# A change to a kernel

A Trainium2 kernel in Tile for eight cores. Each change is traced through the code before it is run; then its result is given, and at the end why.

## The inputs

From the reference program:

~~~python
D_MODEL = 1024
BATCH = 1
SEQ = 1024
DEPTH = 1
HEAD_DIM = 64
MLA_HEADS = 8
MLA_Q_RANK = 256
MLA_KV_RANK = 128
MLA_NOPE_DIM = 64
MLA_ROPE_DIM = 32
MLA_V_DIM = HEAD_DIM
ROPE_THETA = 10000.0
DIL_HEADS = 8
DIL_PAIRS = ((128, 1), (512, 4), (2048, 16))
DIL_BLOCK = 128
DIL_WIDTH = DIL_HEADS * HEAD_DIM
MLA_WIDTH = MLA_HEADS * MLA_V_DIM
MIX_WIDTH = MLA_WIDTH + DIL_WIDTH
IN_SPLITS = (MLA_Q_RANK, MLA_KV_RANK, MLA_ROPE_DIM, DIL_WIDTH, DIL_WIDTH, DIL_WIDTH)
IN_WIDTH = sum(IN_SPLITS)
D_FF = 2816
CONV_WIDTH = 3
Q_BLOCK = 128
DN_ALPHA = (2.0 * DEPTH) ** 0.25
DN_BETA = (8.0 * DEPTH) ** -0.25
LN_EPS = 1e-5
RMS_EPS = 1e-6
kernel_name = "hybrid_mla_dilated_swa_convffn_deepnorm"
_drawn_inputs = setup_float32
def setup_float32(seed: int = 0) -> dict:
    key = jax.random.key(0)
    ks = jax.random.split(key, 17)
    f32 = jnp.float32
    x = jax.random.normal(ks[0], (BATCH, SEQ, D_MODEL), f32)
    col_scale = jnp.concatenate([jnp.ones((IN_WIDTH - DIL_WIDTH,), f32),
                                 jnp.full((DIL_WIDTH,), DN_BETA, f32)])
    w_in = jax.random.normal(ks[1], (D_MODEL, IN_WIDTH), f32) * D_MODEL ** -0.5 * col_scale
    g_cq = 1.0 + 0.02 * jax.random.normal(ks[2], (MLA_Q_RANK,), f32)
    g_ckv = 1.0 + 0.02 * jax.random.normal(ks[3], (MLA_KV_RANK,), f32)
    w_uq = jax.random.normal(ks[4], (MLA_Q_RANK, MLA_HEADS, MLA_NOPE_DIM + MLA_ROPE_DIM), f32) * MLA_Q_RANK ** -0.5
    w_uk = jax.random.normal(ks[5], (MLA_KV_RANK, MLA_HEADS, MLA_NOPE_DIM), f32) * MLA_KV_RANK ** -0.5
    w_uv = jax.random.normal(ks[6], (MLA_KV_RANK, MLA_HEADS, MLA_V_DIM), f32) * MLA_KV_RANK ** -0.5 * DN_BETA
    w_o = jax.random.normal(ks[7], (MIX_WIDTH, D_MODEL), f32) * MIX_WIDTH ** -0.5 * DN_BETA
    ln1_g = 1.0 + 0.02 * jax.random.normal(ks[8], (D_MODEL,), f32)
    ln1_b = 0.02 * jax.random.normal(ks[9], (D_MODEL,), f32)
    w_up = jax.random.normal(ks[10], (D_MODEL, 2 * D_FF), f32) * D_MODEL ** -0.5 * DN_BETA
    conv_w = jax.random.normal(ks[11], (CONV_WIDTH, 2 * D_FF), f32) * CONV_WIDTH ** -0.5
    conv_b = 0.01 * jax.random.normal(ks[12], (2 * D_FF,), f32)
    w_down = jax.random.normal(ks[13], (D_FF, D_MODEL), f32) * D_FF ** -0.5 * DN_BETA
    ln2_g = 1.0 + 0.02 * jax.random.normal(ks[14], (D_MODEL,), f32)
    ln2_b = 0.02 * jax.random.normal(ks[15], (D_MODEL,), f32)
    return {"x": x, "w_in": w_in, "g_cq": g_cq, "g_ckv": g_ckv, "w_uq": w_uq,
            "w_uk": w_uk, "w_uv": w_uv, "w_o": w_o, "ln1_g": ln1_g, "ln1_b": ln1_b,
            "w_up": w_up, "conv_w": conv_w, "conv_b": conv_b, "w_down": w_down,
            "ln2_g": ln2_g, "ln2_b": ln2_b}
def setup_float32(seed=0):
    import zlib
    import numpy as np
    out = dict(_drawn_inputs(seed))
    spreads = {}
    factors = {'g_cq': 8.0,
     'g_ckv': 8.0,
     'ln1_g': 8.418,
     'ln1_b': 8.096,
     'conv_b': 27.479,
     'ln2_g': 23.723,
     'ln2_b': 23.681}
    for name, (base, spread) in spreads.items():
        noise = np.random.default_rng([zlib.crc32(name.encode()), seed]).standard_normal(out[name].shape)
        drawn = base * np.exp(spread * noise) if base else spread * noise
        out[name] = __import__('jax').numpy.asarray(drawn.astype(out[name].dtype))
    for name, factor in factors.items():
        out[name] = (out[name] * factor).astype(out[name].dtype)
    return out
def setup_inputs():
    return {k: jnp.asarray(v).astype(jnp.bfloat16) for k, v in setup_float32(0).items()}
~~~

## The kernel

This version passes the check below. Lines that stand in the diff are not repeated here, as marked.

~~~python
import math
from contextlib import ExitStack
import numpy as np
from concourse import bass, mybir
AX = ("core_a", "core_b", "hbm")
S = 1024
D = 1024
# ... lines 8 to 13 stand in the diff
BF = mybir.dt.bfloat16
F16 = mybir.dt.float16
F32 = mybir.dt.float32
ACT = mybir.ActivationFunctionType
ALU = mybir.AluOpType
AXL = mybir.AxisListType
def input_shard_spec():
    return {
        "w_uq": (None, AX, None),
        "w_uk": (None, AX, None),
        "w_uv": (None, AX, None),
    }
def _tables():
    q = np.arange(128)[:, None]
    k = np.arange(128)[None, :]
    t1 = np.zeros((8, 128, 8, 128), np.float32)
    for dlt in range(8):
        d = 128 * dlt + q - k
        c = ((d >= 0) & (d <= 128)).astype(np.float32)
        c += (d >= 0) & (d % 4 == 0) & (d <= 512)
        c += (d >= 0) & (d % 16 == 0)
        lc = np.where(c > 0, np.log(np.maximum(c, 1.0)), NEG)
        for h in range(8):
            t1[h, :, 7 - dlt, :] = np.where(c > 0, lc - 2.0 ** -(h + 1) * d, NEG)
    t2 = t1[:, :, ::-1, :].transpose(0, 3, 2, 1)
    tri = np.where(q >= k, 0.0, NEG)
    eye = np.eye(128)
    con = np.concatenate([eye, tri, tri.T], 1).astype(np.float16)
    fr = 10000.0 ** (-np.arange(16) / 16.0)
# ... lines 43 to 49 stand in the diff
            sel[p, 2 * (p - 1) + e, e] = 1.0
    return (
        np.ascontiguousarray(t1.reshape(8, 128, 1024)).astype(np.float16),
        np.ascontiguousarray(t2.reshape(8, 128, 1024)).astype(np.float16),
        con,
        cs,
        rp,
        sel,
    )
def kernel(tc, ins, outs):
    nc = tc.nc
    out = outs[0]
    x = ins["x"]
    w_in = ins["w_in"]
    t1n, t2n, conn, csn, rpn, seln = _tables()
    t1d = nc.inline_tensor(t1n, name="t1tab")
    t2d = nc.inline_tensor(t2n, name="t2tab")
    cond = nc.inline_tensor(conn, name="contab")
    csd = nc.inline_tensor(csn, name="cstab")
    rpd = nc.inline_tensor(rpn, name="rptab")
    seld = nc.inline_tensor(seln, name="seltab")
    with ExitStack() as top:
        cp = top.enter_context(tc.sbuf_pool(name="cp", bufs=1))
        wp = top.enter_context(tc.sbuf_pool(name="wp", bufs=1))
        pid = nc.sync.partition_id()
        gpid = nc.gpsimd.partition_id()
        xo = cp.tile([128, D], BF, name="xo")
        nc.sync.dma_start(out=xo[:], in_=x[0, bass.ds(pid * 128, 128), :])
        con = cp.tile([128, 384], F16, name="con")
        nc.scalar.dma_start(out=con[:], in_=cond[:, :])
        ident = con[:, 0:128]
        triS = con[:, 128:256]
        triT = con[:, 256:384]
        identb = cp.tile([128, 128], BF, name="identb")
# ... lines 84 to 89 stand in the diff
            ps = att.enter_context(tc.psum_pool(name="ps", bufs=1))
            def ps_big():
                return ps.tile([128, 1024], F32, name="big", tag="big", bufs=2)
            def ps_st(dt=F32, n=512):
                return ps.tile([128, n], dt, name="st", tag="st", bufs=2)
            def ps_o():
                return ps.tile([128, 512], F32, name="o", tag="o", bufs=1)
# ... lines 97 to 110 stand in the diff
                    out=wd[:, :, s, :],
                    in_=w_in[:, bass.ds(pid * 64 + (416 + 512 * s), 64)].rearrange("(k p) n -> p k n", p=128),
                )
            t1 = ap.tile([128, 1024], F16, name="t1")
# ... lines 115 to 133 stand in the diff
            nc.gpsimd.dma_start(out=wq[:, :, 96:112], in_=uq[:, :, 80:96])
            nc.gpsimd.dma_start(out=wq[:, :, 112:128], in_=uq[:, :, 64:80])
# ... lines 136 to 177 stand in the diff
            junk = ap.tile([128, 256], F32, name="junk")
            ss = ap.tile([128, 2], F32, name="ss")
            nc.scalar.activation(junk[:, 0:256], pc[:, 0:256], ACT.Square, scale=1.0 / 16.0, accum_out=ss[:, 0:1])
            nc.scalar.activation(
                junk[:, 0:128], pc[:, 256:384], ACT.Square, scale=1.0 / math.sqrt(128.0), accum_out=ss[:, 1:2]
            )
            rs = ap.tile([128, 2], F32, name="rs")
            nc.gpsimd.tensor_scalar_add(rs[:], ss[:], 1e-6)
            nc.gpsimd.tensor_tensor(rs[:], rs[:], mh[:], op=ALU.pow)
            cn = ap.tile([128, 512], F16, name="cn")
            nc.gpsimd.memset(cn[:, 384:512], 0.0)
            nc.scalar.mul(cn[:, 0:256], pc[:, 0:256], rs[:, 0:1])
            nc.vector.tensor_scalar_mul(cn[:, 256:384], pc[:, 256:384], rs[:, 1:2])
            krt = ap.tile([128, 4, 16], F32, name="krt")
            x1_, x2_ = pc[:, 384:400], pc[:, 400:416]
            co, si = cs[:, 0:16], cs[:, 16:32]
            nc.vector.tensor_tensor(krt[:, 0, :], x1_, co, op=ALU.mult)
            nc.vector.tensor_tensor(krt[:, 1, :], x2_, si, op=ALU.mult)
            nc.vector.tensor_tensor(krt[:, 2, :], x1_, si, op=ALU.mult)
            nc.vector.tensor_tensor(krt[:, 3, :], x2_, co, op=ALU.mult)
            nc.vector.tensor_tensor(cn[:, 448:464], krt[:, 0, :], krt[:, 1, :], op=ALU.subtract)
            nc.vector.tensor_tensor(cn[:, 464:480], krt[:, 2, :], krt[:, 3, :], op=ALU.add)
            pct = ps_o().bitcast(F16) if False else ps.tile([128, 512], F16, name="pct", tag="o", bufs=1)
            for k in range(4):
                nc.tensor.transpose(pct[:, 128 * k : 128 * k + 128], cn[:, 128 * k : 128 * k + 128], ident)
            cT = ap.tile([128, 512], F16, name="cT")
            for k in range(3):
# ... lines 205 to 217 stand in the diff
            QM = ap.tile([128, S], F16, name="QM")
            KM = ap.tile([128, S], F16, name="KM")
            VM = ap.tile([128, 8, 65], F16, name="VM")
            nc.gpsimd.memset(QD[64:65, :], 0.0)
            nc.gpsimd.memset(KD[64:65, :], 1.0)
            nc.gpsimd.memset(KM[96:97, :], 1.0)
            nc.gpsimd.memset(VD[:, :, 64:65], 1.0)
            nc.gpsimd.memset(VM[:, :, 64:65], 1.0)
            wqk = wd[:, :, 0:2, :].rearrange("p k s n -> p k (s n)")
            for hf in range(2):
# ... lines 228 to 234 stand in the diff
            pv = ps_o()
            for i in range(8):
# ... lines 237 to 243 stand in the diff
                    )
            nc.scalar.copy(VD[:, :, 0:64], pv[:].rearrange("p (i e) -> p i e", i=8))
            oT = cp.tile([128, 8, 128], F16, name="oT")
            oc = ap.tile([128, 8, 128], F16, name="oc")
            negm = ap.tile([128, 16], F16, name="negm")
            mx = ap.tile([128, 8], F32, name="mx")
            jk = ap.tile([128, 1024], F16, name="jk")
            def phase1(QT, KT, kr, i, dil):
                n = 128 * (i + 1)
                sps = ps_big()
                for c0 in range(0, n, 512):
                    c1 = min(n, c0 + 512)
                    last = c1 == n
                    nc.tensor.matmul(
                        sps[:, c0:c1], QT[0:kr, 128 * i : 128 * i + 128], KT[0:kr, c0:c1],
                        start=True, stop=(dil or not last),
                    )
                if dil:
                    nc.vector.tensor_tensor_reduce(
                        out=jk[:, 0:n], in0=sps[:, 0:n], in1=t1[:, 1024 - n : 1024], scale=1.0, scalar=-60000.0,
                        op0=ALU.add, op1=ALU.max, accum_out=mx[:, i : i + 1],
                    )
                    nm = negm[:, i : i + 1]
                    nc.vector.tensor_scalar_mul(nm, mx[:, i : i + 1], -1.0)
                else:
                    nc.tensor.matmul(sps[:, n - 128 : n], ident, triS, start=False, stop=True)
                    nm = negm[:, 8 + i : 9 + i]
                    nc.vector.tensor_reduce(nm, sps[:, 0:n], axis=AXL.X, op=ALU.max, negate=True)
                pm = ps_m()
                nc.tensor.matmul(pm[:], nm.broadcast_to([128, 128]), ident, start=True, stop=True)
                r = 64 if dil else 96
                nc.scalar.copy(QT[r : r + 1, 128 * i : 128 * i + 128], pm[r : r + 1, :])
            def phase2(QT, KT, V1, kr, hf, dil):
                ops = ps_o()
                ov = ops[:, 0:260].rearrange("p (i e) -> p i e", e=65)
                nj = 4 * hf + 4
                for j in range(nj):
                    q0 = max(512 * hf, 128 * j)
                    n = 512 * hf + 512 - q0
                    stp = ps_st()
                    diag = q0 == 128 * j
                    nc.tensor.matmul(
                        stp[:, 0:n], KT[0:kr, 128 * j : 128 * j + 128], QT[0:kr, q0 : q0 + n],
                        start=True, stop=not (dil or diag),
                    )
                    if dil:
                        d0 = q0 - 128 * j
                        nc.tensor.matmul(stp[:, 0:n], ident, t2[:, d0 : d0 + n], start=False, stop=True)
                    elif diag:
                        nc.tensor.matmul(stp[:, 0:128], ident, triT, start=False, stop=True)
                    p = pt.tile([128, 512], F16, name="p")
                    nc.scalar.activation(p[:, 0:n], stp[:, 0:n], ACT.Exp)
                    for i in range(q0 // 128, 4 * hf + 4):
                        c = 128 * i - q0
                        nc.tensor.matmul(
                            ov[:, i - 4 * hf, :], p[:, c : c + 128], V1[:, j, :], start=(j == 0 and i == 4 * hf), stop=(j == nj - 1)
                        )
                rz = pt.tile([128, 4, 1], F32, name="rz", bufs=2)
                nc.vector.reciprocal(rz[:], ov[:, :, 64:65])
                a = 64 if dil else 0
                nc.vector.tensor_tensor(
                    oc[:, 4 * hf : 4 * hf + 4, a : a + 64], ov[:, :, 0:64], rz[:].broadcast_to([128, 4, 64]), op=ALU.mult
                )
                if not dil:
                    tp = ps_st(F16, 512)
# ... lines 309 to 318 stand in the diff
                for k in range(2):
                    nc.tensor.matmul(
                        pq[:], wq[:, k, :], cg[:, 4 * hf : 4 * hf + 4, 128 * k : 128 * k + 128],
                        start=(k == 0), stop=(k == 1),
                    )
                nc.scalar.mul(QM[0:64, sl], pq[0:64, :], SCALE)
                ra = pt.tile([128, 512], F32, name="ra", bufs=1)
                rb = pt.tile([128, 512], F32, name="rb", bufs=1)
                nc.vector.tensor_tensor(ra[64:96, :], pq[64:96, :], rp[64:96, sl], op=ALU.mult)
                nc.vector.tensor_tensor(rb[64:96, :], pq[96:128, :], rp[96:128, sl], op=ALU.mult)
                nc.vector.tensor_tensor(QM[64:96, sl], ra[64:96, :], rb[64:96, :], op=ALU.add)
                pk = ps_st()
                nc.tensor.matmul(pk[:], wkv[:], cg[:, 4 * hf : 4 * hf + 4, 256:384], start=True, stop=True)
                nc.scalar.copy(KM[0:64, sl], pk[0:64, :])
                nc.gpsimd.tensor_copy(
                    KM[64:96, sl].rearrange("p (r t) -> p r t", r=4), cg[64:96, 4 * hf : 4 * hf + 4, 384:512]
                )
            pv2 = ps_o()
            for i in range(8):
                nc.tensor.matmul(
# ... lines 339 to 355 stand in the diff
            mix = ps_big()
            for n in range(2):
                for k in range(8):
                    nc.tensor.matmul(
                        mix[:, 512 * n : 512 * n + 512], mT[:, k, :], wo[:, k, 512 * n : 512 * n + 512],
                        start=(k == 0), stop=(k == 7),
                    )
            r1 = cp.tile([128, D], F32, name="r1")
            st1 = cp.tile([128, 2, 6], F32, name="st1")
            for n in range(2):
                sl = slice(512 * n, 512 * n + 512)
                nc.vector.scalar_tensor_tensor(
                    r1[:, sl], xo[:, sl], ALPHA, mix[:, sl], op0=ALU.mult, op1=ALU.add
                )
                nc.vector.bn_stats(st1[:, n, :], r1[:, sl])
        with ExitStack() as ffn:
# ... lines 372 to 399 stand in the diff
                )
                cc.wait_inc(recv, inc, acquire=[hg[:]])
            x1T = fp.tile([128, 8, 130], BF, name="x1T")
            for k in range(8):
                pst = ps.tile([128, 128], BF, name="tp", tag="u", bufs=6)
                nc.tensor.transpose(pst[:], xn[:, 128 * k : 128 * k + 128], identb[:])
                gk, bk = par2[:, 3 + k : 4 + k], par2[:, 11 + k : 12 + k]
                if k % 2:
                    nc.scalar.activation(x1T[:, k, 2:130], pst[:], ACT.Identity, scale=gk, bias=bk)
                else:
                    nc.vector.tensor_scalar(x1T[:, k, 2:130], pst[:], gk, bk, op0=ALU.mult, op1=ALU.add)
# ... lines 411 to 443 stand in the diff
                    nc.scalar.activation(
                        y[:, s, :], u[:, s, 2:130], ACT.Identity,
                        scale=par1[:, 2, ct : ct + 1], bias=par1[:, 3, ct : ct + 1],
                    )
                    for t in (1, 0):
                        nc.vector.scalar_tensor_tensor(
                            y[:, s, :], u[:, s, t : t + 128], par1[:, t, ct : ct + 1], y[:, s, :],
                            op0=ALU.mult, op1=ALU.add,
                        )
# ... lines 453 to 483 stand in the diff
            nc.sync.dma_start(out=out[0, :, :].rearrange("(r p) n -> p r n", p=128), in_=ya[:])
~~~

## The check

Each version is built for the chip and then run in the instruction-level simulator with its race detector on. The run must end, and the outputs must be finite and agree with the reference within bounds. A version can fail by a data race, a semaphore race, a deadlock, NaN or inf, wrong values, a read of memory that it has not written, or a refusal by the build. The simulator fills memory that was never written with NaN and refuses most reads of bytes that still belong to an earlier tile. Tile gives a tile its slot at its first write; tiles of one tag take their slots in the order in which the code first writes them, while other ready work may be reordered; a deadlock over slots is found when the kernel is built. The race detector takes semaphore waits and drains, with what follows from them, as order. Queue order serves between TensorE's matmuls and transposes, except in the row-tile case below; on another engine it does not order a compute instruction's write after an earlier compute instruction's read, whatever the distance. It also counts as data races, when nothing orders them, two engines on one PSUM bank and 32-partition quadrant, reads included; two matmuls from different row tiles of one tiling mode into one bank and quadrant; and two Pool instructions in which different Q7 cores both read or both write the same 16 partitions, the cores being counted from each operand's start partition. A wait on an engine's compute instruction covers its earlier compute instructions. Most reads of SBUF or PSUM bytes last written under another tensor's name are refused, padding included.

## Change 1, to the kernel above

~~~diff
--- before.py
+++ after.py
@@ -8,6 +8,8 @@
 DFF = 2816
 NT = 8
 NEG = -30000.0
+EARLY = 7
+LAG = 6
 ALPHA = 2.0 ** 0.25
 SCALE = 1.0 / math.sqrt(96.0)
 G8 = [list(range(8))]
@@ -43,7 +45,7 @@
     ang = np.arange(S)[:, None] * fr[None]
     cs = np.concatenate([np.cos(ang), np.sin(ang)], 1).astype(np.float32)
     cT, sT = np.cos(ang).T * SCALE, np.sin(ang).T * SCALE
-    rp = np.concatenate([cT, cT, -sT, sT], 0).astype(np.float32)
+    rp = np.concatenate([cT, cT, -sT, sT], 0).astype(np.float16)
     sel = np.zeros((8, 16, 2), np.float32)
     for p in range(1, 8):
         for e in range(2):
@@ -84,6 +86,33 @@
         nc.vector.tensor_copy(identb[:], ident)
         mh = cp.tile([128, 2], F32, name="mh")
         nc.gpsimd.memset(mh[:], -0.5)
+        eps = cp.tile([128, 1], F32, name="eps")
+        nc.gpsimd.memset(eps[:], 1e-5)
+        gb = cp.tile([128, 4, D], BF, name="gb")
+        par1 = cp.tile([128, 4, 44], F32, name="par1")
+        par2 = cp.tile([128, 19], F32, name="par2")
+        selb = cp.tile([16, 2], BF, name="selb")
+        bz = cp.tile([128, 8], F32, name="bz")
+        stream = []
+        def wload(dst, src):
+            d = nc.sync.dma_start(out=dst, in_=src)
+            if len(stream) >= 3:
+                tc.add_manual_dep(
+                    d.ins, stream[-3].ins.name,
+                    mybir.DependencyInfo(mybir.DependencyClass.Sync, mybir.DependencyReason.DATA),
+                    reason="bounded weight stream",
+                )
+            stream.append(d)
+        def load_chunk(pool, c):
+            wu = pool.tile([128, 8, 2, 256], BF, name=f"wup{c}")
+            for s in range(2):
+                wload(
+                    wu[:, :, s, :],
+                    ins["w_up"][:, DFF * s + 256 * c : DFF * s + 256 * c + 256].rearrange("(k p) n -> p k n", p=128),
+                )
+            wn = pool.tile([128, 2, D], BF, name=f"wdn{c}")
+            wload(wn[:], ins["w_down"][256 * c : 256 * c + 256, :].rearrange("(k p) n -> p k n", p=128))
+            return wu, wn
         with ExitStack() as att:
             ap = att.enter_context(tc.sbuf_pool(name="ap", bufs=1))
             pt = att.enter_context(tc.sbuf_pool(name="pt", bufs=4))
@@ -97,14 +126,11 @@
             def ps_m(dt=F32, n=128):
                 return ps.tile([128, n], dt, name="m", tag="m", bufs=1)
             wc = ap.tile([128, 8, 416], BF, name="wc")
-            nc.sync.dma_start(out=wc[:], in_=w_in[:, 0:416].rearrange("(k p) n -> p k n", p=128))
-            xr = []
-            for i in range(4):
-                t = pt.tile([128, 2, D], BF, name="xr", bufs=2)
+            for s in range(2):
                 nc.sync.dma_start(
-                    out=t[:], in_=x[0, 256 * i : 256 * i + 256, :].rearrange("(t p) n -> p t n", p=128)
-                )
-                xr.append(t)
+                    out=wc[:, 4 * s : 4 * s + 4, :],
+                    in_=w_in[512 * s : 512 * s + 512, 0:416].rearrange("(k p) n -> p k n", p=128),
+                )
             wd = ap.tile([128, 8, 3, 64], BF, name="wd")
             for s in range(3):
                 nc.sync.dma_start(
@@ -115,19 +141,21 @@
             nc.sync.dma_start(out=t1[:], in_=t1d[bass.ds(pid, 1), :, :].rearrange("o p n -> (o p) n"))
             t2 = ap.tile([128, 1024], F16, name="t2")
             nc.sync.dma_start(out=t2[:], in_=t2d[bass.ds(pid, 1), :, :].rearrange("o p n -> (o p) n"))
+            p2 = ap.tile([19, 128], BF, name="p2")
+            nc.scalar.dma_start(out=p2[0:2, :], in_=ins["g_cq"][:].rearrange("(a p) -> a p", p=128))
+            nc.scalar.dma_start(out=p2[2:3, :], in_=ins["g_ckv"][:].rearrange("(a p) -> a p", p=128))
+            nc.scalar.dma_start(out=p2[3:11, :], in_=ins["ln1_g"][:].rearrange("(a p) -> a p", p=128))
+            nc.scalar.dma_start(out=p2[11:19, :], in_=ins["ln1_b"][:].rearrange("(a p) -> a p", p=128))
             cs = ap.tile([128, 32], F32, name="cs")
-            nc.gpsimd.dma_start(out=cs[:], in_=csd[bass.ds(gpid * 128, 128), :])
-            sel = cp.tile([16, 2], F32, name="sel")
-            nc.gpsimd.dma_start(out=sel[:], in_=seld[bass.ds(gpid, 1), :, :].rearrange("o p n -> (o p) n"))
-            selb = cp.tile([16, 2], BF, name="selb")
-            nc.gpsimd.tensor_copy(selb[:], sel[:])
-            p2 = ap.tile([19, 128], BF, name="p2")
-            nc.gpsimd.dma_start(out=p2[0:2, :], in_=ins["g_cq"][:].rearrange("(a p) -> a p", p=128))
-            nc.gpsimd.dma_start(out=p2[2:3, :], in_=ins["g_ckv"][:].rearrange("(a p) -> a p", p=128))
-            nc.gpsimd.dma_start(out=p2[3:11, :], in_=ins["ln1_g"][:].rearrange("(a p) -> a p", p=128))
-            nc.gpsimd.dma_start(out=p2[11:19, :], in_=ins["ln1_b"][:].rearrange("(a p) -> a p", p=128))
-            rp = ap.tile([128, 1024], F32, name="rp")
-            nc.gpsimd.dma_start(out=rp[64:128, :], in_=rpd[:, :])
+            nc.sync.dma_start(out=cs[:], in_=csd[bass.ds(pid * 128, 128), :])
+            gv = ap.tile([1, 4, D], BF, name="gv")
+            for i, nm in enumerate(("ln1_g", "ln1_b", "ln2_g", "ln2_b")):
+                nc.gpsimd.dma_start(out=gv[:, i, :], in_=ins[nm][:].unsqueeze(0))
+            p1 = ap.tile([44, 4, 128], BF, name="p1")
+            nc.gpsimd.dma_start(
+                out=p1[:, 0:3, :], in_=ins["conv_w"][:, :].rearrange("j (t p) -> t j p", p=128)
+            )
+            nc.gpsimd.dma_start(out=p1[:, 3, :], in_=ins["conv_b"][:].rearrange("(t p) -> t p", p=128))
             wq = ap.tile([128, 2, 128], BF, name="wq")
             uq = ins["w_uq"][:, 0, :].rearrange("(k p) n -> p k n", p=128)
             nc.gpsimd.dma_start(out=wq[:, :, 0:96], in_=uq)
@@ -136,42 +164,46 @@
             wkv = ap.tile([128, 128], BF, name="wkv")
             nc.gpsimd.dma_start(out=wkv[:, 0:64], in_=ins["w_uk"][:, 0, :])
             nc.gpsimd.dma_start(out=wkv[:, 64:128], in_=ins["w_uv"][:, 0, :])
-            p1 = ap.tile([44, 4, 128], BF, name="p1")
-            nc.gpsimd.dma_start(
-                out=p1[:, 0:3, :], in_=ins["conv_w"][:, :].rearrange("j (t p) -> t j p", p=128)
-            )
-            nc.gpsimd.dma_start(out=p1[:, 3, :], in_=ins["conv_b"][:].rearrange("(t p) -> t p", p=128))
+            rp = ap.tile([128, 1024], F16, name="rp")
+            nc.gpsimd.dma_start(out=rp[64:128, :], in_=rpd[:, :])
+            sel = ap.tile([16, 2], F32, name="sel")
+            nc.sync.dma_start(out=sel[:], in_=seld[bass.ds(pid, 1), :, :].rearrange("o p n -> (o p) n"))
+            nc.gpsimd.tensor_copy(selb[:], sel[:])
+            hz = ap.tile([128, 1], F32, name="hz")
+            hzd = nc.inline_tensor(np.array([[0.0]] + [[1.0]] * 7, np.float32), name="hztab")
+            nc.sync.dma_start(out=hz[:], in_=hzd[bass.ds(pid, 1), :].broadcast_to([128, 1]))
             wo = wp.tile([128, 8, D], BF, name="wo", tag="wo")
-            for s in range(2):
-                nc.sync.dma_start(
-                    out=wo[64 * s : 64 * s + 64, :, :],
-                    in_=ins["w_o"][512 * s : 512 * s + 512, :].rearrange("(r p) n -> p r n", p=64),
-                )
-            wup = []
-            for c in range(11):
-                t = wp.tile([128, 8, 2, 256], BF, name=f"wup{c}")
+            for c in range(2):
                 for s in range(2):
-                    nc.sync.dma_start(
-                        out=t[:, :, s, :],
-                        in_=ins["w_up"][:, DFF * s + 256 * c : DFF * s + 256 * c + 256].rearrange(
-                            "(k p) n -> p k n", p=128
-                        ),
-                    )
-                wup.append(t)
-            par2 = cp.tile([128, 19], F32, name="par2")
-            pm = ps_m(BF, 19)
-            nc.tensor.transpose(pm[:, 0:19], p2[:, :], identb[0:19, 0:19])
-            nc.vector.tensor_copy(par2[:], pm[:, 0:19])
+                    wload(
+                        wo[64 * s : 64 * s + 64, 4 * c : 4 * c + 4, :],
+                        ins["w_o"][512 * s + 256 * c : 512 * s + 256 * c + 256, :].rearrange("(r p) n -> p r n", p=64),
+                    )
+            wch = [load_chunk(wp, c) for c in range(EARLY)]
             def transpose_block(src, dst, eng):
                 pst = ps_st(BF, 1024)
                 for k in range(8):
                     nc.tensor.transpose(pst[:, 128 * k : 128 * k + 128], src[:, 128 * k : 128 * k + 128], identb[:])
-                if eng == 0:
-                    nc.vector.tensor_copy(dst, pst[:].rearrange("p (k t) -> p k t", k=8))
-                else:
-                    nc.scalar.copy(dst, pst[:].rearrange("p (k t) -> p k t", k=8))
+                for hh in range(2):
+                    v = pst[:, 512 * hh : 512 * hh + 512].rearrange("p (k t) -> p k t", k=4)
+                    if hh == 0:
+                        nc.vector.tensor_copy(dst[:, 0:4, :], v)
+                    else:
+                        nc.scalar.copy(dst[:, 4:8, :], v)
             xoT = ap.tile([128, 8, 128], BF, name="xoT")
-            transpose_block(xo[:, :], xoT[:], 0)
+            transpose_block(xo[:, :], xoT, 0)
+            xT = [ap.tile([128, 8, 4, 128], BF, name=f"xT{i}") for i in range(2)]
+            with tc.collective(
+                replica_groups=G8, shared_outs=[xT[0][:], xT[1][:]], sems=2, stream="x"
+            ) as cc:
+                incs = [
+                    cc.remote_dma_broadcast_einops(
+                        xT[i][:], xoT[:, 4 * i : 4 * i + 4, :], remote_sem=cc.sems[i], repeat="R p k t -> S p R k t"
+                    )
+                    for i in range(2)
+                ]
+                for i in range(2):
+                    cc.wait_inc(cc.sems[i], incs[i], acquire=[xT[i][:]])
             pc = ps_o()
             for k in range(8):
                 nc.tensor.matmul(pc[:, 0:416], xoT[:, k, :], wc[:, k, :], start=(k == 0), stop=(k == 7))
@@ -205,13 +237,30 @@
                 nc.scalar.mul(cT[:, 128 * k : 128 * k + 128], pct[:, 128 * k : 128 * k + 128], par2[:, k : k + 1])
             nc.vector.tensor_copy(cT[:, 384:512], pct[:, 384:512])
             cg = ap.tile([128, 8, 512], F16, name="cg")
-            with tc.collective(replica_groups=G8, shared_outs=[cg[:]], sems=1) as cc:
+            with tc.collective(replica_groups=G8, shared_outs=[cg[:]], sems=1, stream="c") as cc:
                 (recv,) = cc.sems
                 inc = cc.remote_dma_broadcast_einops(cg[:], cT[:], remote_sem=recv, repeat="R p f -> S p R f")
                 cc.wait_inc(recv, inc, acquire=[cg[:]])
-            xT = ap.tile([128, 8, S], BF, name="xT")
-            for i in range(8):
-                transpose_block(xr[i // 2][:, i % 2, :], xT[:, :, 128 * i : 128 * i + 128], i % 2)
+            pm = ps_m(BF, 19)
+            nc.tensor.transpose(pm[:, 0:19], p2[:, :], identb[0:19, 0:19])
+            nc.vector.tensor_copy(par2[:], pm[:, 0:19])
+            nc.vector.tensor_scalar_mul(bz[:], par2[:, 11:19], hz[:])
+            for j in range(4):
+                pm = ps_m(BF, 44)
+                nc.tensor.transpose(pm[:, 0:44], p1[:, j, :], identb[0:44, 0:44])
+                nc.vector.tensor_copy(par1[:, j, :], pm[:, 0:44])
+            one = ap.tile([1, 128], BF, name="one")
+            nc.gpsimd.memset(one[:], 1.0)
+            for i in range(4):
+                pg = ps_big()
+                for n in range(2):
+                    nc.tensor.matmul(
+                        pg[:, 512 * n : 512 * n + 512], one[:], gv[:, i, 512 * n : 512 * n + 512], start=True, stop=True
+                    )
+                if i % 2:
+                    nc.vector.tensor_copy(gb[:, i, :], pg[:])
+                else:
+                    nc.scalar.copy(gb[:, i, :], pg[:])
             QD = ap.tile([128, S], F16, name="QD")
             KD = ap.tile([128, S], F16, name="KD")
             VD = ap.tile([128, 8, 65], F16, name="VD")
@@ -228,7 +277,7 @@
                 pq = ps_st()
                 for k in range(8):
                     nc.tensor.matmul(
-                        pq[:], wqk[:, k, :], xT[:, k, 512 * hf : 512 * hf + 512], start=(k == 0), stop=(k == 7)
+                        pq[:], wqk[:, k, :], xT[k // 4][:, 4 * hf : 4 * hf + 4, k % 4, :], start=(k == 0), stop=(k == 7)
                     )
                 nc.scalar.mul(QD[0:64, 512 * hf : 512 * hf + 512], pq[0:64, :], 0.125)
                 nc.vector.tensor_copy(KD[0:64, 512 * hf : 512 * hf + 512], pq[64:128, :])
@@ -237,7 +286,7 @@
                 for k in range(8):
                     nc.tensor.matmul(
                         pv[:, 64 * i : 64 * i + 64],
-                        xT[:, k, 128 * i : 128 * i + 128],
+                        xT[k // 4][:, i, k % 4, :],
                         wd[:, k, 2, :],
                         start=(k == 0),
                         stop=(k == 7),
@@ -309,10 +358,9 @@
                     for i in range(4):
                         nc.tensor.transpose(tp[:, 128 * i : 128 * i + 128], oc[:, 4 * hf + i, :], ident)
                     nc.vector.tensor_copy(oT[:, 4 * hf : 4 * hf + 4, :], tp[:].rearrange("p (i t) -> p i t", i=4))
-            for hf in range(2):
-                for i in range(4 * hf, 4 * hf + 4):
-                    phase1(QD, KD, 65, i, True)
-                phase2(QD, KD, VD, 65, hf, True)
+            for i in range(8):
+                phase1(QD, KD, 65, i, True)
+            phase2(QD, KD, VD, 65, 0, True)
             for hf in range(2):
                 sl = slice(512 * hf, 512 * hf + 512)
                 pq = ps_st()
@@ -339,17 +387,16 @@
                     pv2[:, 64 * i : 64 * i + 64], cg[:, i, 256:384], wkv[:, 64:128], start=True, stop=True
                 )
             nc.scalar.copy(VM[:, :, 0:64], pv2[:].rearrange("p (i e) -> p i e", i=8))
-            for hf in range(2):
-                for i in range(4 * hf, 4 * hf + 4):
-                    phase1(QM, KM, 96, i, False)
-                phase2(QM, KM, VM, 97, hf, False)
-            par1 = cp.tile([128, 4, 44], F32, name="par1")
-            for j in range(4):
-                pm = ps_m(BF, 44)
-                nc.tensor.transpose(pm[:, 0:44], p1[:, j, :], identb[0:44, 0:44])
-                nc.vector.tensor_copy(par1[:, j, :], pm[:, 0:44])
+            for i in range(4):
+                phase1(QM, KM, 96, i, False)
+            phase2(QD, KD, VD, 65, 1, True)
+            for i in range(4, 8):
+                phase1(QM, KM, 96, i, False)
+            phase2(QM, KM, VM, 97, 0, False)
+            phase2(QM, KM, VM, 97, 1, False)
+            nc.scalar.preload_act_table(ACT.Sqrt)
             mT = cp.tile([128, 8, 128], F16, name="mT")
-            with tc.collective(replica_groups=G8, shared_outs=[mT[:]], sems=1) as cc:
+            with tc.collective(replica_groups=G8, shared_outs=[mT[:]], sems=1, stream="o") as cc:
                 (recv,) = cc.sems
                 inc = cc.remote_dma_broadcast_einops(mT[:], oT[:], remote_sem=recv, rearrange="R p S f -> S p R f")
                 cc.wait_inc(recv, inc, acquire=[mT[:]])
@@ -372,28 +419,17 @@
             fp = ffn.enter_context(tc.sbuf_pool(name="fp", bufs=1, reuse_waits="tile"))
             fw = ffn.enter_context(tc.sbuf_pool(name="fw", bufs=3, reuse_waits="tile"))
             ps = ffn.enter_context(tc.psum_pool(name="ps2", bufs=1, reuse_waits="tile"))
-            wdn = fp.tile([128, 22, D], BF, name="wdn")
-            for c in range(0, 22, 4):
-                e = min(22, c + 4)
-                nc.sync.dma_start(
-                    out=wdn[:, c:e, :],
-                    in_=ins["w_down"][128 * c : 128 * e, :].rearrange("(k p) n -> p k n", p=128),
-                )
-            gb = {}
-            for nm in ("ln1_g", "ln1_b", "ln2_g", "ln2_b"):
-                t = fp.tile([128, D], BF, name=nm)
-                nc.gpsimd.dma_start(out=t[:], in_=ins[nm][:].unsqueeze(0).broadcast_to([128, D]))
-                gb[nm] = t
+            wch += [load_chunk(fp, c) for c in range(EARLY, 11)]
             mv = cp.tile([128, 2], F32, name="mv")
             rstd = cp.tile([128, 1], F32, name="rstd")
             nc.vector.bn_aggr(mv[:], st1[:].rearrange("p a b -> p (a b)"))
-            nc.gpsimd.tensor_scalar_add(rstd[:], mv[:, 1:2], 1e-5)
-            nc.gpsimd.tensor_tensor(rstd[:], rstd[:], mh[:, 0:1], op=ALU.pow)
+            nc.scalar.activation(rstd[:], mv[:, 1:2], ACT.Sqrt, bias=eps[:])
+            nc.vector.reciprocal(rstd[:], rstd[:])
+            nc.scalar.preload_act_table(ACT.Gelu_apprx_tanh)
             xn = fp.tile([128, D], BF, name="xn")
             nc.vector.tensor_scalar(xn[:], r1[:], mv[:, 0:1], rstd[:], op0=ALU.subtract, op1=ALU.mult)
-            hl = fp.tile([2, D], BF, name="hl")
             hg = fp.tile([16, D], BF, name="hg")
-            with tc.collective(replica_groups=G8, shared_outs=[hg[:]], sems=1) as cc:
+            with tc.collective(replica_groups=G8, shared_outs=[hg[:]], sems=1, stream="h") as cc:
                 (recv,) = cc.sems
                 inc = cc.remote_dma_broadcast_einops(
                     hg[:], xn[126:128, :], remote_sem=recv, repeat="R p f -> S (R p) f"
@@ -411,33 +447,27 @@
             ph = ps.tile([128, 8, 2], F32, name="ph", tag="u", bufs=6)
             for k in range(8):
                 nc.tensor.matmul(ph[:, k, :], hg[:, 128 * k : 128 * k + 128], selb[:], start=True, stop=True)
-            hz = fp.tile([128, 1], F32, name="hz")
-            nc.gpsimd.dma_start(out=hz[:], in_=nc.inline_tensor(
-                np.array([[0.0]] + [[1.0]] * 7, np.float32), name="hztab")[bass.ds(gpid, 1), :].broadcast_to([128, 1]))
-            bz = fp.tile([128, 8], F32, name="bz")
-            nc.vector.tensor_scalar_mul(bz[:], par2[:, 11:19], hz[:])
             for e in range(2):
                 hm = fp.tile([128, 8], F32, name=f"hm{e}")
                 nc.vector.tensor_tensor(hm[:], ph[:, :, e], par2[:, 3:11], op=ALU.mult)
                 nc.vector.tensor_tensor(x1T[:, :, e], hm[:], bz[:], op=ALU.add)
             x1a = fp.tile([128, D], F32, name="x1a")
-            nc.gpsimd.tensor_tensor(x1a[:], xn[:], gb["ln1_g"][:], op=ALU.mult)
-            nc.gpsimd.tensor_tensor(x1a[:], x1a[:], gb["ln1_b"][:], op=ALU.add)
-            acc = ps.tile([128, D], F32, name="acc")
+            nc.gpsimd.tensor_tensor(x1a[:], xn[:], gb[:, 0, :], op=ALU.mult)
+            nc.gpsimd.tensor_tensor(x1a[:], x1a[:], gb[:, 1, :], op=ALU.add)
+            acc = [ps.tile([128, 512], F32, name=f"acc{n}") for n in range(2)]
             h = fp.tile([128, 22, 128], BF, name="h")
-            def down(j):
-                for n in range(2):
-                    nc.tensor.matmul(
-                        acc[:, 512 * n : 512 * n + 512], h[:, j, :], wdn[:, j, 512 * n : 512 * n + 512],
-                        start=(j == 0), stop=(j == 21),
-                    )
+            def down(j, n):
+                nc.tensor.matmul(
+                    acc[n][:], h[:, j, :], wch[j // 2][1][:, j % 2, 512 * n : 512 * n + 512],
+                    start=(j == 0), stop=(j == 21),
+                )
             for j in range(22):
                 u = ps.tile([128, 2, 130], F32, name="u", tag="u", bufs=6)
                 y = fw.tile([128, 2, 128], F32, name="y")
                 for s in range(2):
                     for k in range(8):
                         nc.tensor.matmul(
-                            u[:, s, :], wup[j // 2][:, k, s, 128 * (j % 2) : 128 * (j % 2) + 128], x1T[:, k, :],
+                            u[:, s, :], wch[j // 2][0][:, k, s, 128 * (j % 2) : 128 * (j % 2) + 128], x1T[:, k, :],
                             start=(k == 0), stop=(k == 7),
                         )
                     ct = 22 * s + j
@@ -453,31 +483,34 @@
                 gl = fw.tile([128, 128], F32, name="gl")
                 nc.scalar.activation(gl[:], y[:, 1, :], ACT.Gelu_apprx_tanh)
                 nc.gpsimd.tensor_tensor(h[:, j, :], gl[:], y[:, 0, :], op=ALU.mult)
-                if j >= 3:
-                    down(j - 3)
-            for j in range(19, 22):
-                down(j)
+                if j >= LAG:
+                    down(j - LAG, 0)
+                    down(j - LAG, 1)
+            nc.scalar.preload_act_table(ACT.Sqrt)
+            for n in range(2):
+                for j in range(22 - LAG, 22):
+                    down(j, n)
             r2 = r1
             st2 = fp.tile([128, 2, 6], F32, name="st2")
             for n in range(2):
                 sl = slice(512 * n, 512 * n + 512)
                 nc.vector.scalar_tensor_tensor(
-                    r2[:, sl], x1a[:, sl], ALPHA, acc[:, sl], op0=ALU.mult, op1=ALU.add
+                    r2[:, sl], x1a[:, sl], ALPHA, acc[n][:], op0=ALU.mult, op1=ALU.add
                 )
                 nc.vector.bn_stats(st2[:, n, :], r2[:, sl])
             mv2 = fp.tile([128, 2], F32, name="mv2")
             rstd2 = fp.tile([128, 1], F32, name="rstd2")
             nc.vector.bn_aggr(mv2[:], st2[:].rearrange("p a b -> p (a b)"))
-            nc.gpsimd.tensor_scalar_add(rstd2[:], mv2[:, 1:2], 1e-5)
-            nc.gpsimd.tensor_tensor(rstd2[:], rstd2[:], mh[:, 0:1], op=ALU.pow)
+            nc.scalar.activation(rstd2[:], mv2[:, 1:2], ACT.Sqrt, bias=eps[:])
+            nc.vector.reciprocal(rstd2[:], rstd2[:])
             yo = fp.tile([128, D], BF, name="yo")
             for n in range(2):
                 sl = slice(512 * n, 512 * n + 512)
                 nc.vector.tensor_scalar(r2[:, sl], r2[:, sl], mv2[:, 0:1], rstd2[:], op0=ALU.subtract, op1=ALU.mult)
-                nc.vector.tensor_tensor(r2[:, sl], r2[:, sl], gb["ln2_g"][:, sl], op=ALU.mult)
-                nc.vector.tensor_tensor(yo[:, sl], r2[:, sl], gb["ln2_b"][:, sl], op=ALU.add)
+                nc.vector.tensor_tensor(r2[:, sl], r2[:, sl], gb[:, 2, sl], op=ALU.mult)
+                nc.vector.tensor_tensor(yo[:, sl], r2[:, sl], gb[:, 3, sl], op=ALU.add)
             ya = wp.tile([128, 8, D], BF, name="ya", tag="wo")
-            with tc.collective(replica_groups=G8, shared_outs=[ya[:]], sems=1) as cc:
+            with tc.collective(replica_groups=G8, shared_outs=[ya[:]], sems=1, stream="y") as cc:
                 (recv,) = cc.sems
                 inc = cc.remote_dma_broadcast_einops(ya[:], yo[:], remote_sem=recv, repeat="R p f -> S p R f")
                 cc.wait_inc(recv, inc, acquire=[ya[:]])
~~~

### Trace

1. Hunks in order.
   - Constants: `EARLY = 7`, `LAG = 6`.
   - `rp` table: now float16.
   - Early `cp` tiles: `eps`, `gb`, `par1`, `par2`, `selb`, `bz`. Helpers `wload` and `load_chunk` are new.
   - `wc`: loaded in two halves. The `xr` loads are removed.
   - Parameter loads: `p2` goes to the scalar queue, `cs` to sync. `gv` and `p1` are on gpsimd.
   - `rp` tile F16; `sel` and `hz` on sync; `wo` in four pieces; seven weight chunks. The `par2` transpose and copy are removed here.
   - `transpose_block`: split over two engines. A new collective "x" fills `xT[0]`, `xT[1]`.
   - After the `cg` collective: `par2`, `bz`, `par1`, `one`, `gb` are produced.
   - QD/KD/VD matmuls: read the new `xT` layout.
   - phase1/phase2: reordered. Table preloads; collective streams named.
   - FFN: four late chunks in `fp`, Sqrt plus reciprocal, `acc` as two tiles, `down(j, n)`, lag 6, `gb` slices.

2. Weight-stream dependency. `wload` adds an edge from `stream[-3]` to the new DMA. Call 0, 1, 2: no edge. Call 3 depends on call 0. Calls: 4 for `wo`, then 3 per chunk, 21 early and 12 late, 37 in all. Every edge points backwards in trace order, so these edges alone form no cycle. Coverage of `wo`: s=1, c=1 gives rows 768 to 1023 to partitions 64 to 127, k 4 to 7, with `(r p)` at p=64, so r=4. This is the old placement, block r of half s. It closes.

3. Does a chunk index match its use? `wch[j // 2][0]` at j=13 is chunk 6, the last early one, and at j=21 is chunk 10. `range(7, 11)` supplies 7 to 10. `wn` holds rows 256c to 256c+255 as two k blocks, and `j % 2` picks row 128j. Right for j=0, 13 and 21.

4. Space. `wp`: 16384 + 7 × 12288 = 102400 bytes per partition. `cp`: about 20.5 thousand bytes with `gb` at 8192. `ap`: about 71 thousand with `xT` 16384, `gv` 8192, `cg` 8192, `wc` 6656. `pt`: about 8.4 thousand. About 203 thousand bytes against roughly 208 KiB (212992), near 10 thousand left. In the FFN, `fp` and `fw` hold about 72 thousand, less than the attention pools. No refusal follows from this.

5. `rp` as float16. `rpd` is built from the float16 array and DMAed into an F16 tile, so there is no cast. The products read `pq` from PSUM and `rp` from SBUF into F32 `ra`, `rb`. One PSUM input each, legal. Rounding of values at most about 0.1 costs about 2^-11 relative, small.

6. Collective "x". `xoT[:, 4 * i : 4 * i + 4, :]` is [128, 4, 128], and `xT[i]` is [128, 8, 4, 128], the pattern `S p R k t`. The consumer reads `xT[k // 4][:, 4 * hf : 4 * hf + 4, k % 4, :]`: for k=5, hf=1 that is ranks 4 to 7, block 1 of half 1, 4 × 128 = 512 moving columns, the output width of `pq`. For V, `xT[k // 4][:, i, k % 4, :]` is one 128 × 128 block. Each half has its own semaphore and its own `wait_inc`, so neither wait can be met by the other half's increments. What `stream=` does inside the builder is not printed.

7. `transpose_block` now lets `nc.vector.tensor_copy` read `pst[:, 0:512]` and `nc.scalar.copy` read `pst[:, 512:1024]`. BF with 1024 columns is 2048 bytes, exactly one PSUM bank. Do two engines then read one bank and quadrant together? The Trainium skill's PSUM page says read against read collides too. The Bass and Tile notes state that Tile's bank tracker serialises same-bank pairs of two engines within a tensor, and both reads are of one tile `pst`. Ordered, at some cost in time.

8. `par2`, the moved block. Who reads it, and when? The diff's context line, before the "c" collective:
   `nc.scalar.mul(cT[:, 128 * k : 128 * k + 128], pct[:, 128 * k : 128 * k + 128], par2[:, k : k + 1])`, inside `for k in range(3)`.
   At k=0 the scale operand is `par2[:, 0:1]`, at k=1 `par2[:, 1:2]`, at k=2 `par2[:, 2:3]`: the `g_cq` and `g_ckv` gains.

9. Who writes it before that? In the old code `nc.vector.tensor_copy(par2[:], pm[:, 0:19])` stood right after the weight loads, ahead of `xoT`. That line is marked removed. The new code has `par2 = cp.tile([128, 19], F32, name="par2")` at the top, which writes nothing. The only new write is the same `tensor_copy`, placed after `cc.wait_inc(recv, inc, acquire=[cg[:]])`, thus after the `cT` loop and the whole "c" collective.

10. Could an omitted line write it? Between the old removed block and the `cT` loop the text is continuous: `transpose_block`, the "x" collective, `pc`, `junk`, `ss`, `rs`, `cn`, `krt`, `pct`, then `cT`. None names `par2`. The earlier allocation hunk only memsets `mh` and `eps`. So no write precedes the read in any printed line.

11. Could scheduling rescue it? Dependencies are drawn in traced order. The reads come first, so the later `tensor_copy` is a write after a read and is ordered behind them. Moreover the tile gets its slot at its first write, which comes later than the read. The scale bytes are either unplaced or unwritten, NaN-filled memory. The check refuses such a read. NaN would otherwise enter `cT`, then `cg`, then `QM` and `KM`.

12. The same question for the other moved names. `bz` reads `par2` and `hz` after both writes. `par1` is filled before the FFN. `gb` is filled by `pg` copies: `one` [1,128] and `gv` [1, 512] give a K=1 matmul, each output half one bank of the 4096-byte "big" tile. `selb` is copied from `sel` after its DMA. `eps` is memset at the top. Those close by their printed writers.

13. phase1/phase2 order. phase1 writes row 64 of `QD` for i=0 to 7 before either dilated phase2, so `phase2(QD, ..., 1)` reads rows already set. For `QM`, row 96 for i=0 to 7 precedes both MLA phase2 calls. `ps_o` with one buffer still rotates in code order: `pv2` is copied out before `phase2(QD, KD, VD, 65, 1, True)` first writes the next "o" tile. No fault.

14. FFN tail. PSUM: six "u" tiles of one bank each plus `acc0`, `acc1` make eight banks. `down(j - 6, n)` for j=6 to 21 covers 0 to 15, and the tail covers 16 to 21, so start at j=0 and stop at j=21 both occur per tile. `rstd` by Sqrt and `nc.vector.reciprocal` equals the former power.

15. Weighing. The read of `par2` in the `cT` loop precedes its only writer on every schedule, and it is met early, before the "c" collective is sent. Nothing else found fails. The forecast is a refused read of memory never written. A NaN report is the nearest alternative wording, and a build-time complaint about the unplaced tile the next.

Verdict before the run: it reads memory that it has not written, or goes out of bounds (chance of passing: 3 in 100).

### Result

The version read memory that it had not written, or went out of bounds.

~~~text
concourse.bass_interp.WorkerFailure: Worker process crashed during simulation: 1 (exit code 1), 2 (exit code 1), 4 (exit code 1), 6 (exit code 1), 8 (exit code 1)
Worker 1 raised RuntimeError: Attempt to read data for sbuf tensor par2_116 (id: 13) accessed memory that's uninitialized
(The other workers' errors are in this exception's `raised`, and on stderr.)
~~~

## Trying a fix

Steps 8 to 11 found this fault: worker 1's `par2_116` is the tile whose gains the `cT` loop reads before the moved `tensor_copy` writes it. A repair must put that transpose and copy before the loop; `pc = ps_o()` leaves the "x" collective first.

~~~diff
--- before.py
+++ after.py
@@ -205,4 +205,7 @@
                 for i in range(2):
                     cc.wait_inc(cc.sems[i], incs[i], acquire=[xT[i][:]])
+            pm = ps_m(BF, 19)
+            nc.tensor.transpose(pm[:, 0:19], p2[:, :], identb[0:19, 0:19])
+            nc.vector.tensor_copy(par2[:], pm[:, 0:19])
             pc = ps_o()
             for k in range(8):
@@ -242,7 +245,4 @@
                 inc = cc.remote_dma_broadcast_einops(cg[:], cT[:], remote_sem=recv, repeat="R p f -> S p R f")
                 cc.wait_inc(recv, inc, acquire=[cg[:]])
-            pm = ps_m(BF, 19)
-            nc.tensor.transpose(pm[:, 0:19], p2[:, :], identb[0:19, 0:19])
-            nc.vector.tensor_copy(par2[:], pm[:, 0:19])
             nc.vector.tensor_scalar_mul(bz[:], par2[:, 11:19], hz[:])
             for j in range(4):
~~~

`p2` and `identb` are written before the new place, so all 19 columns of `par2` exist before the `cT` loop and before `bz`. The single "m" slot is still used in code order, ahead of the `par1` transposes, and no byte of SBUF or PSUM is added. The first stop came early, so a fault in the later collectives, the late chunks or the FFN tail could still be hidden; the trace found none there. Chance of passing: 85 in 100.

The patched version passed the check.

The run confirms that the order of `par2` was the fault and that nothing behind it fails the check; the patched version was not run on a chip. The patch cures the fault by giving the `cT` reads a writer. It gives up the change's placing of the `par2` copy behind the "c" collective; `bz` and `par1` stay there. Directly before the `cT` loop would serve as well.

## Why change 1 failed

The deciding rule, from the check, is that memory must be written before it is read; traced order makes the late copy a write after the reads, so no schedule can supply them. Before the change the copy after the weight loads protected the `cT` lines.

A chip would be harmed (not run): leftover SBUF bytes would serve as the `g_cq` and `g_ckv` gains, corrupting the first 384 columns of `cT`, then `cg` and the MLA attention.

The trace in hindsight. The forecast was right, and steps 8 to 11 decided it. Recounted: 37 stream calls, 102400 bytes in `wp`, eight PSUM banks, and `down` covering 0 to 15 and 16 to 21 all hold.

Step 6 left the meaning of `stream=` open. The failing run stopped before it could settle this; the patched version keeps those lines, as it does `xT`, `transpose_block` and the reordered phases, and the check accepts them. Between step 11's outcomes the run decided for a refused read.

To carry over. When a block that fills a tile is moved later, list every reader of each tile it fills and confirm that the new write still comes before the first of them in traced order; hoisting the `tile()` call writes nothing.
